# A change to a kernel

A Trainium2 kernel in raw Bass. Each change is traced through the code before it is run; then its result is given, and at the end why.

## The inputs

From the reference program:

~~~python
D_MODEL = 1024
BATCH = 1
SEQ = 1024
DEPTH = 1
N_META = 16
EPS = 1e-6
MLA_HEADS = 8
Q_LORA_RANK = 384
KV_LORA_RANK = 256
QK_NOPE_DIM = 128
QK_ROPE_DIM = 64
V_HEAD_DIM = 128
MLA_WIDTH = MLA_HEADS * V_HEAD_DIM
ROPE_THETA = 10000.0
Q_BLOCK = 128
HGRN_KEY_DIM = 128
HGRN_HEADS = D_MODEL // HGRN_KEY_DIM
HGRN_VAL_DIM = D_MODEL // HGRN_HEADS
HGRN_K_WIDTH = HGRN_HEADS * HGRN_KEY_DIM
HGRN_V_WIDTH = HGRN_HEADS * HGRN_VAL_DIM
CHUNK = 64
SUB_CHUNK = 16
N_SUB = CHUNK // SUB_CHUNK
HGRN_PAD = CHUNK - N_META
D_FF = -(-8 * D_MODEL // (3 * 256)) * 256
IN_SIZES = [Q_LORA_RANK, KV_LORA_RANK, QK_ROPE_DIM,
            HGRN_K_WIDTH, HGRN_K_WIDTH, HGRN_K_WIDTH, HGRN_V_WIDTH, HGRN_V_WIDTH,
            D_MODEL, D_MODEL]
IN_WIDTH = int(sum(IN_SIZES))
IN_SPLIT = [int(v) for v in np.cumsum(IN_SIZES)[:-1]]
kernel_name = "hybrid_mla_hgrn2_gated_encoder"
_drawn_inputs = setup_inputs
def setup_inputs(seed: int = 0) -> dict:
    key = jax.random.key(seed)
    ks = jax.random.split(key, 20)
    f32 = jnp.float32
    nrm = lambda k, shape, fan_in: jax.random.normal(k, shape, f32) * fan_in ** -0.5
    gain = lambda k, shape: 1.0 + 0.02 * jax.random.normal(k, shape, f32)
    return {
        "x": jax.random.normal(ks[0], (BATCH, SEQ, D_MODEL), f32),
        "meta_tokens": jax.random.normal(ks[1], (N_META, D_MODEL), f32),
        "g_mix_pre": gain(ks[2], (DEPTH, D_MODEL)),
        "w_in": nrm(ks[3], (DEPTH, D_MODEL, IN_WIDTH), D_MODEL),
        "g_cq": gain(ks[4], (DEPTH, Q_LORA_RANK)),
        "g_ckv": gain(ks[5], (DEPTH, KV_LORA_RANK)),
        "w_uq": nrm(ks[6], (DEPTH, Q_LORA_RANK, MLA_HEADS * (QK_NOPE_DIM + QK_ROPE_DIM)), Q_LORA_RANK),
        "w_ukv": nrm(ks[7], (DEPTH, KV_LORA_RANK, MLA_HEADS * (QK_NOPE_DIM + V_HEAD_DIM)), KV_LORA_RANK),
        "lb_logits": 0.1 * jax.random.normal(ks[8], (DEPTH + 1, 2, HGRN_K_WIDTH), f32),
        "g_hgrn": gain(ks[9], (DEPTH, HGRN_VAL_DIM)),
        "w_o": nrm(ks[10], (DEPTH, D_MODEL, D_MODEL), D_MODEL),
        "g_mix_post": gain(ks[11], (DEPTH, D_MODEL)),
        "g_ffn_pre": gain(ks[12], (DEPTH, D_MODEL)),
        "w_gate": nrm(ks[13], (DEPTH, D_MODEL, D_FF), D_MODEL),
        "w_up": nrm(ks[14], (DEPTH, D_MODEL, D_FF), D_MODEL),
        "w_down": nrm(ks[15], (DEPTH, D_FF, D_MODEL), D_FF),
        "g_ffn_post": gain(ks[16], (DEPTH, D_MODEL)),
    }
def setup_inputs(seed=0):
    import zlib
    import numpy as np
    out = dict(_drawn_inputs(seed))
    spreads = {}
    factors = {'meta_tokens': 2.798,
     'g_cq': 8.0,
     'g_ckv': 8.0,
     'lb_logits': 22.475,
     'g_hgrn': 25.128,
     'g_mix_post': 3.428,
     'g_ffn_pre': 3.474,
     'g_ffn_post': 17.473}
    for name, (base, spread) in spreads.items():
        noise = np.random.default_rng([zlib.crc32(name.encode()), seed]).standard_normal(out[name].shape)
        drawn = base * np.exp(spread * noise) if base else spread * noise
        out[name] = __import__('jax').numpy.asarray(drawn.astype(out[name].dtype))
    for name, factor in factors.items():
        out[name] = (out[name] * factor).astype(out[name].dtype)
    return out
~~~

## The kernel

This version passes the check below. Parts that the changes do not touch are left out, as marked.

~~~python
from contextlib import ExitStack
import numpy as np
import concourse.bass as bass
from concourse import mybir
F32 = mybir.dt.float32
F32R = mybir.dt.float32r
U32 = mybir.dt.uint32
ACT = mybir.ActivationFunctionType
ALU = mybir.AluOpType
AX = mybir.AxisListType
P = 128
D = 1024
SEQ = 1024
META = 16
L = SEQ + META
ROW = 64
LP = -(-L // ROW) * ROW
RAW = -(-6 * L // ROW) * ROW
EPS = 1e-6
KT = D // P
HEADS = 8
Q_RANK, KV_RANK, ROPE = 384, 256, 64
QT, KVT = Q_RANK // P, KV_RANK // P
# ... lines 24 to 30 left out
HALF = 512
# ... lines 32 to 36 left out
class At:
    def __init__(self, base, j=None, step=1):
        self.base, self.j, self.step = base, j, step
    def count(self, per, k, lag=0):
        n = (self.base - lag) * per + k
        return n if self.j is None else self.j * (per * self.step) + n
    def index(self):
        return self.base if self.j is None else self.j * self.step + self.base
class Signal:
    def __init__(self, sem, per):
        self.sem, self.per = sem, per
    def wait(self, eng, at, k, lag=0):
        n = at.count(self.per, k, lag)
        if at.j is None and n <= 0:
            return
        assert at.j is not None or n > 0
        eng.wait_ge(self.sem, n)
def three(pe, out, wh, wl, xh, xl, start, stop):
    pe.matmul(out, wh, xh, start=start, stop=False)
    pe.matmul(out, wh, xl, start=False, stop=False)
    return pe.matmul(out, wl, xh, start=False, stop=stop)
class Weights:
    def __init__(self, nc, t, sb):
        self.raw = sb("w_raw", [P, 2 * KT * P], F32)
# ... lines 61 to 63 left out
        self.hi, self.lo = (sb(f"w_{n}", [P, 2 * KT * P], F32R) for n in ("hi", "lo"))
        self.sem_in = [Signal(t.sem(f"w_in{i}"), 3 * 16) for i in range(2)]
        self.hi_done, self.lo_done = Signal(t.sem("w_hi_done"), 6), Signal(t.sem("w_lo_done"), 6)
# ... lines 67 to 78 left out
        def sb(name, shape, dt=F32):
            return c.enter_context(nc.sbuf_tensor(name, shape, dt))
# ... lines 81 to 94 left out
        bank = [c.enter_context(nc.psum_tensor(f"n_bank{i}", [P, HALF], F32)) for i in range(BANKS)]
        sum_bank = c.enter_context(nc.psum_tensor("n_sums", [P, HALF], F32))
        sem = t.sem
# ... lines 98 to 362 left out
        self.after = [sum(len(x) for x in chunks[:s + 1]) for s in range(6)]
# ... lines 364 to 395 left out
        def sb(name, shape, dt=F32):
            return c.enter_context(nc.sbuf_tensor(name, shape, dt))
        w_raw, w_hi, w_lo, w_in, w_hi_done, w_lo_done = weights.of_blocks()
        raw = {n: t.raw[:, s * L:s * L + (L if n == "ff" else SEQ)] for s, n in enumerate(IN_HGRN)}
# ... lines 400 to 415 left out
        bank = [c.enter_context(nc.psum_tensor(f"h_bank{i}", [P, HALF], F32)) for i in range(8)]
        ends_bank, in_bank, o_bank, u_bank = bank[4:8]
        def signal(name, per):
            return Signal(t.sem(name), per)
# ... lines 420 to 446 left out
        def place(dd, name, g=0):
# ... lines 448 to 802 left out
                def project(p, h, s):
                    made = projections(p)
                    w_lo_done.wait(pe, p, s + 1)
                    for i, (a, w) in enumerate(made.chunks[s]):
                        e = made.first(s) + i
                        same = [x for x in range(e) if made.banks[x] == made.banks[e]]
                        if same:
                            proj_copied.wait(pe, p, same[-1] + 1)
                        else:
                            last_use = max(x for x in range(N_PROJ) if OF_HEAD.banks[x] == made.banks[e])
                            proj_copied.wait(pe, p, last_use + 1, lag=1)
                        out = bank[made.banks[e]][:, 0:w]
                        for k in range(KT):
                            last = three(pe, out, w_hi[s % 2][:, k, :], w_lo[s % 2][:, k, :], hn_hi[:, k, a:a + w],
                                         hn_lo[:, k, a:a + w], k == 0, k == KT - 1)
                            if k == KT - 1:
                                last.then_inc(proj_done.sem, 1)
                            if h is not None:
                                for at, name, j in PE_STEPS:
                                    if at == e * KT + k:
                                        steps[name](h, j)
# ... lines 824 to 833 left out
def dram_block(x, i):
    return x[bass.ds(i, 1)].rearrange("a p k m -> (a p) k m")
LK = (TT + 1) * P
TAIL = HALF // 2
HEAD = L - TAIL
KEYS = [(0, 384), (384, HEAD - 384), (HEAD, TAIL)]
def key_at(a, w):
    a += LP - L if a >= HEAD else 0
    return slice(a, a + w)
STAGES = 3
class Latents:
    def __init__(self, t, weights, memory, semaphores):
        def sb(name, shape, dt=F32):
            return memory.enter_context(t.nc.sbuf_tensor(name, shape, dt))
        def signal(name, per):
            return Signal(semaphores.enter_context(t.nc.semaphore(name)), per)
        self.mixed_first = sb("mixed_first", [P, KT, HALF])
        with ExitStack() as place:
            self.mixed_parts = {x: place.enter_context(t.nc.sbuf_tensor(f"mixed_first_{x}", [P, KT, HALF], F32R))
# ... lines 853 to 859 stand in the diff
                        signal("aw_in", 16), signal("aw_hi_done", 1), signal("aw_lo_done", 1))
def latents(nc, t, lat):
    with ExitStack() as c:
        def sb(name, shape, dt=F32):
            return c.enter_context(nc.sbuf_tensor(name, shape, dt))
        stage = [sb(f"mv_stage{i}", [P, HALF]) for i in range(STAGES)]
        w_raw = [sb(f"lw_raw{i}", [P, KVT, HALF]) for i in range(2)]
        w_hi = [sb(f"lw_hi{i}", [P, KVT, HALF], F32R) for i in range(2)]
        w_lo = [sb(f"lw_lo{i}", [P, KVT, HALF], F32R) for i in range(2)]
        aw_raw, aw_hi, aw_lo, aw_in, aw_hi_done, aw_lo_done = lat.weights
        TILES = [("ckv", 0), ("ckv", 1), ("cq", 0), ("cq", 1), ("cq", 2)]
        width = {"ckv": L, "cq": SEQ, "kr": L}
        chunks = {"ckv": CHUNKS3, "cq": CHUNKS2}
        raw = {x: t.raw[:, s * L:s * L + width[x[0]]] for s, x in enumerate(LATENTS)}
        square = {x: sb(f"l_square_{x[0]}{x[1]}", [P, width[x[0]]]) for x in TILES}
        rs = {n: sb(f"rs_{n}", [P, width[n]]) for n in ("ckv", "cq")}
        hi, lo = ({n: lat.parts[n, x] for n in ("ckv", "cq")} for x in ("hi", "lo"))
        turned = sb("kr_turned", [P, L])
        bank = [c.enter_context(nc.psum_tensor(f"l_bank{i}", [P, HALF], F32)) for i in range(8)]
        sum_banks = {"cq": bank[3:5], "ckv": bank[5:8]}
        sem = t.sem
        w_in, table_in = [sem(f"lw_in{i}") for i in range(2)], sem("table_in")
        w_hi_done, w_lo_done = sem("lw_hi_done"), sem("lw_lo_done")
# ... lines 883 to 885 left out
        scaled, hi_done, lo_done = ([{n: sem(f"{e}_{n}") for n in width} for e in ("scaled", "hi_done", "lo_done")])
# ... lines 887 to 891 left out
        with nc.Block() as block:
# ... lines 893 to 897 left out
                sp.dma_start(aw_raw[:], t.d["w_head"][0]).then_inc(aw_in.sem, 16)
# ... lines 899 to 915 left out
            def _(act):
# ... lines 917 to 946 left out
                for u in range(len(units)):
                    value_copy(u)
                    if u % 2 and u // 2 < QT:
                        latent_hi("cq", u // 2)
                    if u == 2:
                        weight_hi(1)
# ... lines 953 to 959 stand in the diff
            @block.vector
            def _(dve):
                for x in BY_DVE:
                    dve.tensor_tensor(square[x][:], raw[x], raw[x], ALU.mult).then_inc(squared[x], 1)
                dve.wait_ge(table_in, 16)
                dve.tensor_tensor(turned[:], raw["kr", 0], lat.table[:], ALU.mult).then_inc(turned_done, 1)
                for n, tiles in (("ckv", KVT), ("cq", QT)):
# ... lines 967 to 969 left out
                    for i in range(tiles):
                        dve.wait_ge(hi_done[n], i + 1)
                        dve.wait_ge(scaled[n], i + 1)
                        dve.scalar_tensor_tensor(out=lo[n][:, i, 0:width[n]], in0=raw[n, i], scalar=t.gain(n, i),
                                                 in1=hi[n][:, i, 0:width[n]].bitcast(F32), op0=ALU.mult,
# ... lines 975 to 983 stand in the diff
                    for i in range(tiles):
# ... lines 985 to 1006 left out
def attention_heads(nc, t, weights, lat, used):
    with ExitStack() as c:
        def sb(name, shape, dt=F32):
            return c.enter_context(nc.sbuf_tensor(name, shape, dt))
        rec = [sb(f"rec{i}", [P, HALF]) for i in range(2)]
        mixed_second = sb("mixed_second", [P, HALF])
# ... lines 1013 to 1023 stand in the diff
        LAST = L - P
# ... lines 1025 to 1030 stand in the diff
        turned_lo = [sb(f"prob_lo{i}", [P, HALF], F32R) for i in range(RING)]
# ... lines 1032 to 1057 stand in the diff
                                                                            "p_done"))
        turn_done, p_hi, p_lo, pv_done = (signal(n, 2 * TILES) for n in ("turn_done", "p_hi", "p_lo", "pv_done"))
        gated, mix_done = signal("gated", 2), signal("mix_done", 2)
# ... lines 1061 to 1074 left out
        with nc.Block() as block:
            @block.sync
# ... lines 1077 to 1088 stand in the diff
                        sp.dma_start(v_raw[:, 0:TT, :], t.d_mv[:, 0:TT, bass.ts(hp, P)]).then_inc(v_in.sem, 16)
                        sp.dma_start(v_raw[META_AT:P, TT, :],
                                     t.d_mv[0:META, TT, bass.ts(hp, P)]).then_inc(v_in.sem, 16)
                    if h is not None:
                        hh = h.index()
                        for i in range(2):
                            mix_done.wait(sp, h, i + 1, lag=1)
                            cols = slice(i * HALF, (i + 1) * HALF)
                            sp.dma_start(gate[i][:], dram_head(t.d_ga, hh)[:, cols]).then_inc(gate_in[i].sem, 16)
                            sp.dma_start(rec[i][:], dram_head(t.d_r, hh)[:, cols]).then_inc(gate_in[i].sem, 16)
# ... lines 1099 to 1105 stand in the diff
                iterations(sp, both)
            @block.gpsimd
            def _(pool):
                pool.memset(minus_scale[:], -SM_SCALE).then_inc(cleared, 1)
# ... lines 1110 to 1122 stand in the diff
                    pool.tensor_tensor(v["lo", par][:], v_raw, v["hi", par][:].bitcast(F32), ALU.subtract
# ... lines 1124 to 1129 stand in the diff
                            else:
                                weights(p, 2)
                        if cur is not None and (p is not None or cur[1] == 0):
# ... lines 1133 to 1135 left out
                            pool.tensor_tensor(mixed(x, i), mixed(x, i), rec[i][:].unsqueeze(1), ALU.add
                                               ).then_inc(mix_done.sem, 1)
                iterations(pool, both)
            @block.scalar
            def _(act):
# ... lines 1141 to 1147 stand in the diff
                        par = p.base % 2
                        piece_done.wait(act, p, i + 1)
# ... lines 1150 to 1162 stand in the diff
                    pv_done.wait(act, p, 0, lag=1)
                    act.copy(v["hi", par][:], v_raw).then_inc(v_hi_done.sem, 1)
# ... lines 1165 to 1181 left out
                def split_high(k):
                    if k == 0:
                        piece_done.wait(act, At(HEADS - 1), NP_)
                    mix_done.wait(act, At(k), 1)
                    act.copy(lat.mixed_parts["hi"][:, k, :], lat.mixed_first[:, k, :]).then_inc(first_hi, 1)
                def segment(cur, nxt, p, which):
# ... lines 1188 to 1200 stand in the diff
                            if 2 * j + 3 < TILES:
# ... lines 1202 to 1204 left out
                        if j == 1 and p is not None:
                            if which == 0:
# ... lines 1207 to 1223 stand in the diff
                        return
                    for which, (cur, nxt) in enumerate(segments(p, h)):
                        segment(cur, nxt, p, which)
                iterations(act, both)
            @block.vector
# ... lines 1229 to 1256 stand in the diff
                    head_done.wait(dve, x, e + 1)
# ... lines 1258 to 1288 left out
                def split_low(k):
                    dve.wait_ge(first_hi, k + 1)
                    dve.tensor_tensor(lat.mixed_parts["lo"][:, k, :], lat.mixed_first[:, k, :],
                                      lat.mixed_parts["hi"][:, k, :].bitcast(F32), ALU.subtract).then_inc(first_lo, 1)
                def segment(cur, nxt, p, which):
                    last = p is None
# ... lines 1295 to 1305 stand in the diff
                        if cur is not None:
                            low(cur, 2 * j + 2)
                        if nxt is not None:
                            find_shift(nxt, j)
                        if cur is not None and 2 * j + 3 < TILES:
                            low(cur, 2 * j + 3)
                        if nxt is not None and j:
# ... lines 1313 to 1318 stand in the diff
                        h, i = cur
                        pv_done.wait(dve, h, (i + 1) * TILES)
                        gate_in[i].wait(dve, h, 32)
                        if i:
# ... lines 1323 to 1340 stand in the diff
                        begin(p)
# ... lines 1342 to 1346 left out
            def _(pe):
                def project(p, i):
                    _, first_w, n, of, a, w, out = PIECES[i]
                    if i == 0:
# ... lines 1351 to 1378 stand in the diff
                    qs = slice(j * P, (j + 1) * P)
                    for n, (q, k) in enumerate((("hi", "hi"), ("hi", "lo"), ("lo", "hi"))):
# ... lines 1381 to 1410 stand in the diff
                def turn(cur, k):
                    h, i = cur
                    p_lo.wait(pe, h, i * TILES + k - 1)
# ... lines 1414 to 1420 left out
                def multiply(cur, k, p=None):
                    h, i = cur
                    par = h.base % 2
# ... lines 1424 to 1431 stand in the diff
                          k == TILES - 1).then_inc(pv_done.sem, 1)
                def segment(cur, nxt, p, which):
# ... lines 1434 to 1444 stand in the diff
                        if cur is not None:
# ... lines 1446 to 1452 stand in the diff
                            multiply(cur, 2 * j + 1)
# ... lines 1454 to 1475 stand in the diff
                        return
                    for which, (cur, nxt) in enumerate(segments(p, h)):
# ... lines 1478 to 1480 left out
def output_and_ffn(nc, t, weights, mixed_first, mixed_out, last_mixed, last_rec):
    with ExitStack() as c:
        def sb(name, shape, dt=F32):
            return c.enter_context(nc.sbuf_tensor(name, shape, dt))
# ... lines 1485 to 1487 left out
        MP_ = KT // 2
        DIRECT = 4
# ... lines 1490 to 1494 left out
        w_raw, w_hi, w_lo = weights.blocks()
# ... lines 1496 to 1499 left out
        in_first = {x: sb(f"ffn_in0_{x}", [P, KT, HALF], F32R) for x in ("hi", "lo")}
# ... lines 1501 to 1507 left out
        in_second = {x: sb(f"ffn_in1_{x}", [P, KT, HALF], F32R) for x in ("hi", "lo")}
# ... lines 1509 to 1512 left out
        t_parts = {x: sb(f"t_{x}", [P, 4, MP_, HALF], F32R) for x in ("hi", "lo")}
        bank = [c.enter_context(nc.psum_tensor(f"f_bank{i}", [P, HALF], F32)) for i in range(8)]
# ... lines 1515 to 1558 left out
        sem = t.sem
        w_in = [sem(f"fw_in{i}") for i in range(2)]
        w_hi_done, w_lo_done, w_used = sem("fw_hi_done"), sem("fw_lo_done"), sem("fw_used")
        OUT_BLOCKS = 2 * KT
        TILES = 2 * DIRECT
# ... lines 1564 to 2019 left out
                    dve.tensor_tensor(in_second["lo"][:, k, :], mixed_raw[:, k, :], in_second["hi"][:, k, :].bitcast(F32),
                                      ALU.subtract).then_inc(m_lo, 1)
# ... lines 2022 to 2037 left out
                    dve.tensor_tensor(ffn_in[s]["lo"][:, m, :], n[s][:, m, :], ffn_in[s]["hi"][:, m, :].bitcast(F32),
                                      ALU.subtract).then_inc(n_lo, 1)
# ... lines 2040 to 2063 left out
                    dve.tensor_tensor(t_parts["lo"][:, i], t_raw[i], t_parts["hi"][:, i].bitcast(F32), ALU.subtract
                                      ).then_inc(t_lo_done, 1)
# ... lines 2066 to 2086 left out
                    dve.tensor_tensor(hidden("lo", s, f), hidden_raw(s, f), hidden("hi", s, f).bitcast(F32), ALU.subtract
                                      ).then_inc(hid_lo, 1)
# ... lines 2089 to 2286 left out
                def project(b, between=(None, None)):
                    s = b // KT
                    if b:
                        pe.wait_ge(w_lo_done, b)
                    if b >= 2:
                        pe.wait_ge(o_squared, b - 1)
                    for k in range(KT):
                        if b == KT:
                            pe.wait_ge(m_lo, k + 1)
                        last = three(pe, bank[b % 2][:], w_hi[b % 2][:, k, :], w_lo[b % 2][:, k, :],
                                     mixed[s]["hi"][:, k, :], mixed[s]["lo"][:, k, :], k == 0, k == KT - 1)
                        if k == between[0]:
                            between[1]()
                    last.then_inc(o_done, 1)
# ... lines 2301 to 2407 left out
    def sem(self, name):
        handle = self.sems.enter_context(self.nc.semaphore(name))
        self.taken.append(handle)
        return handle
# ... lines 2412 to 2414 left out
    def const(self, name):
        i = [n for n, _ in CONSTS].index(name)
        return self.consts[:, i * P:(i + 1) * P]
# ... lines 2418 to 2428 left out
    parts = [np.ones((P, P)), s == q, s % 64 == q % 64, s <= q, s > q]
    return np.ascontiguousarray(np.concatenate([np.asarray(x, np.float32) for x in parts], axis=1))
# ... lines 2431 to 2434 left out
    cos, sin = np.cos(ang), np.sin(ang)
    return np.ascontiguousarray(np.concatenate([cos, cos, -sin, sin], axis=0).astype(np.float32))
def bass_hybrid_encoder_layer(nc, d, out):
    with ExitStack() as ctx:
# ... lines 2439 to 2443 left out
        t.d_mixed = nc.dram_tensor("mixed", (HEADS, P, HALF), F32, kind="Internal").ap()
# ... lines 2445 to 2454 left out
        ctx.enter_context(nc.sbuf_tensor("to_row", [P, 40], F32))
        weights = Weights(nc, t, lambda name, shape, dt: ctx.enter_context(nc.sbuf_tensor(name, shape, dt)))
        with nc.sbuf_tensor("raw", [P, RAW], F32) as raw:
            t.raw = raw
            with nc.sbuf_tensor("hn_hi", [P, KT, LP], F32R) as hi, nc.sbuf_tensor("hn_lo", [P, KT, LP], F32R) as lo, \
# ... lines 2460 to 2472 left out
def moving_last(w, n, m):
    return np.asarray(w).reshape(n, P, m).transpose(1, 0, 2)
def lay_out(x, meta_tokens, g_mix_pre, w_in, g_cq, g_ckv, w_uq, w_ukv, lb_logits, g_hgrn, w_o, g_mix_post,
# ... lines 2476 to 2480 left out
    at = np.cumsum([0, Q_RANK, KV_RANK, ROPE] + [D] * 7)
# ... lines 2482 to 2485 left out
    swap = np.concatenate([np.arange(ROPE), np.arange(ROPE // 2, ROPE), np.arange(ROPE // 2)])
    kr = moving_last(w[:, col["kr"] + swap], KT, P)
# ... lines 2488 to 2497 stand in the diff
    a["w_v"] = w_v.reshape(P, KVT, 2, HALF).transpose(2, 0, 1, 3)
    tiles = lambda m, n, k: np.stack([moving_last(np.asarray(m)[:, i * P:(i + 1) * P], k, P) for i in range(n)])
# ... lines 2500 to 2506 left out
    a["gains"] = np.concatenate([
        columns(g_mix_pre[0], KT), columns(g_cq[0], QT), columns(g_ckv[0], KVT), columns(g_hgrn[0], 1),
# ... lines 2509 to 2514 stand in the diff
    from concourse.bass_utils import run_bass_kernel_spmd
# ... lines 2516 to 2523 left out
~~~

## The check

Each version is built for the chip and then run in the instruction-level simulator with its race detector on. The run must end, and the outputs must be finite and agree with the reference within bounds. A version can fail by a data race, a semaphore race, a deadlock, NaN or inf, wrong values, a read of memory that it has not written, or a refusal by the build. The simulator fills memory that was never written with NaN and refuses most reads of bytes that still belong to an earlier tile.

## Change 1, to the kernel above

~~~diff
--- before.py
+++ after.py
@@ -853,7 +853,9 @@
                                 for x in ("hi", "lo")}
         self.parts = {(n, x): sb(f"{n}_{x}", [P, k, w], F32R)
                       for n, k, w in (("cq", QT, SEQ), ("ckv", KVT, LK)) for x in ("hi", "lo")}
-        self.kr = sb("kr_pair", [P, LP], F32R)
+        self.kr = {"hi": sb("kr_hi", [P, LP], F32R)}
+        with ExitStack() as place:
+            self.kr["lo"] = place.enter_context(t.nc.sbuf_tensor("kr_lo", [P, LP], F32R))
         self.table = sb("rope_table", [P, LP])[:, 0:L]
         self.values_out = [semaphores.enter_context(t.nc.semaphore(f"mv_out{i}")) for i in range(STAGES)]
         self.weights = (*(x[0] for x in weights.blocks()),
@@ -953,7 +955,7 @@
                     if u == 6:
                         for x, (a, w) in enumerate(KEYS):
                             act.wait_ge(folded, x + 1)
-                            act.copy(lat.kr[:, key_at(a, w)], bank[x][:, 0:w]).then_inc(hi_done["kr"], 1)
+                            act.copy(lat.kr["hi"][:, key_at(a, w)], bank[x][:, 0:w]).then_inc(hi_done["kr"], 1)
                     if u == 8:
                         act.wait_ge(aw_in.sem, 16)
                         act.copy(aw_hi[:], aw_raw[:]).then_inc(aw_hi_done.sem, 1)
@@ -975,9 +977,9 @@
                                                  op1=ALU.subtract).then_inc(lo_done[n], 1)
                 for x, (a, w) in enumerate(KEYS):
                     dve.wait_ge(hi_done["kr"], x + 1)
-                    low = slice(P - ROPE, P)
-                    dve.tensor_tensor(lat.kr[low, key_at(a, w)], bank[x][low, 0:w],
-                                      lat.kr[low, key_at(a, w)].bitcast(F32), ALU.subtract).then_inc(lo_done["kr"], 1)
+                    dve.tensor_tensor(lat.kr["lo"][:, key_at(a, w)], bank[x][:, 0:w],
+                                      lat.kr["hi"][:, key_at(a, w)].bitcast(F32), ALU.subtract
+                                      ).then_inc(lo_done["kr"], 1)
             @block.tensor
             def _(pe):
                 for n, tiles in (("ckv", KVT), ("cq", QT)):
@@ -1013,11 +1015,10 @@
         both_parts = ("hi", "lo")
         cq, ckv = ({x: lat.parts[n, x] for x in both_parts} for n in ("cq", "ckv"))
         kr = lat.kr
-        table = lat.table
         w_raw, w_hi, w_lo, w_in, w_hi_done, w_lo_done = lat.weights
         q_nope = {(x, i): sb(f"q_nope_{x}{i}", [P, HALF], F32R) for x in both_parts for i in range(2)}
         gate, *rope_parts = weights.halves_of_second()
-        q_rope = {(x, i): rope_parts[n][i] for n, x in enumerate(both_parts) for i in range(2)}
+        q_rope = {(b, i): rope_parts[b][i] for b in range(2) for i in range(2)}
         q_turned = sb("q_turned", [P, HALF])
         k_nope = {(x, i): sb(f"k_nope_{x}{i}", [P, LP], F32R) for x in both_parts for i in range(2)}
         TILES, QS = TT + 1, HALF // P
@@ -1025,6 +1026,7 @@
         META_AT = P - META
         v_raw = t.raw[:, QS * L:QS * L + TILES * P].rearrange("p (k m) -> p k m", k=TILES)
         v = {(x, i): sb(f"v_{x}{i}", [P, TILES, P], F32R) for x in both_parts for i in range(2)}
+        q_swapped = t.raw[:, QS * L + TILES * P:QS * L + TILES * P + HALF]
         prob = [t.raw[:, 0:QS * L].rearrange("p (j k) -> p j k", j=QS), sb("prob1", [P, QS, L])]
         RING = 3
         turned_hi = [sb(f"prob_hi{i}", [P, HALF], F32R) for i in range(RING)]
@@ -1032,26 +1034,39 @@
         top, top_tail, shift = ([sb(f"{n}{i}", [P, QS]) for i in range(2)] for n in ("top", "top_tail", "shift"))
         sums, sums_tail, inv = ([sb(f"{n}{i}", [P, QS]) for i in range(2)] for n in ("sums", "sums_tail", "inv"))
         minus_scale = sb("minus_scale", [P, 1])
+        q_raw = sb("q_raw", [P, HALF])
+        turn_table = [sb(f"turn_table{i}", [P, SEQ]) for i in range(2)]
         def mixed(h, i):
             return mixed_second[:].unsqueeze(1) if i else lat.mixed_first[:, bass.ds(h.index(), 1), :]
         s_bank = [c.enter_context(nc.psum_tensor(f"a_scores{i}", [P, 2 * HALF], F32)) for i in range(2)]
         bank = [c.enter_context(nc.psum_tensor(f"a_bank{i}", [P, HALF], F32)) for i in range(4)]
         tail_bank, turn_bank, o_bank = bank[0], bank[1:3], bank[3]
         first, second = s_bank[0][:, 0:HALF], s_bank[0][:, HALF:2 * HALF]
-        PIECES = [("k", 2 * QT, KVT, ckv, a, w, out) for (a, w), out in zip(KEYS, (first, second, tail_bank[:]))]
-        for i in range(2):
-            PIECES.append((f"nope{i}", 0, QT, cq, i * HALF, HALF, first))
-            PIECES.append((f"rope{i}", QT, QT, cq, i * HALF, HALF, second))
+        K, NOPE, ROPES = (first_w for first_w in (QT, 0, QT + KVT))
+        keys_of = [("k", K, KVT, ckv, a, w, out) for (a, w), out in zip(KEYS, (first, first, tail_bank[:]))]
+        nope_of = [("nope", NOPE, QT, cq, i * HALF, HALF, second) for i in range(2)]
+        PIECES = [keys_of[0], nope_of[0], keys_of[1], keys_of[2], nope_of[1]]
         NP_ = len(PIECES)
-        OF_SEGMENT = (range(5), range(5, 7))
-        BY_ACT = [i for i, piece in enumerate(PIECES) if not piece[0].startswith("rope")]
+        OF_SEGMENT = (range(4), range(4, 5))
+        SWAPS = [slice(i * ROPE // 2, (i + 1) * ROPE // 2) for i in range(4)]
+        ROWS = [slice(b * ROPE, (b + 1) * ROPE) for b in range(2)]
+        def even(p):
+            return p is not None and p.base % 2 == 0
+        def pair(p):
+            return At(p.base // 2, p.j, 1)
+        def after(p):
+            return At(p.base + 1, p.j, p.step)
+        def width_of(p):
+            return KT if even(p) else QT + KVT
         def signal(name, per):
             return Signal(t.sem(name), per)
         cleared = t.sem("attention_cleared")
         v_in, v_hi_done, v_lo_done = signal("av_in", 32), signal("av_hi_done", 1), signal("av_lo_done", 1)
-        piece_done, piece_hi, piece_read = (signal("a_piece", NP_), signal("a_piece_hi", len(BY_ACT)),
-                                            signal("a_read", NP_))
-        fold_done, fold_hi, fold_lo = signal("fold_done", 2), signal("fold_hi", 2), signal("fold_lo", 2)
+        piece_done, piece_hi, piece_read = (signal(n, NP_) for n in ("a_piece", "a_piece_hi", "a_read"))
+        rope_done, rope_raw, rope_cos, rope_swapped = (signal("rope_done", 2), signal("rope_raw", 2),
+                                                       signal("rope_cos", 2), signal("rope_swapped", 8))
+        rope_added, rope_hi, rope_lo = signal("rope_added", 2), signal("rope_hi", 4), signal("rope_lo", 4)
+        turns_in = t.sem("turns_in")
         head_done, s_done = signal("s_head_done", 2 * QS), signal("s_done", 2 * QS)
         top_done, shift_done = signal("top_done", 4 * QS), signal("shift_done", 2 * QS)
         exp_done, sum_done, inv_done, p_done = (signal(n, 2 * QS) for n in ("exp_done", "sum_done", "inv_done",
@@ -1077,12 +1092,14 @@
             def _(sp):
                 for s in used:
                     sp.sem_clear(s)
+                for i in range(2):
+                    sp.dma_start(turn_table[i][:], t.d["turns"][i]).then_inc(turns_in, 16)
                 def both(p, h):
                     if p is not None:
                         v_hi_done.wait(sp, p, 1, lag=1)
                         v_lo_done.wait(sp, p, 1, lag=1)
                         if p.j is None and p.base == 0:
-                            sp.wait_ge(cleared, 4)
+                            sp.wait_ge(cleared, 2)
                             for n, out in enumerate(lat.values_out):
                                 sp.wait_ge(out, 16 * len(range(n, 2 * (TT + 1), STAGES)))
                         hp = p.index()
@@ -1099,7 +1116,9 @@
                     if p is not None:
                         w_hi_done.wait(sp, p, 1)
                         w_lo_done.wait(sp, p, 1)
-                        sp.dma_start(w_raw[:], dram_block(t.d["w_head"], p.index() + 1)).then_inc(w_in.sem, 16)
+                        n = width_of(after(p))
+                        sp.dma_start(w_raw[:, 0:n, :], dram_block(t.d["w_head"], p.index() + 1)[:, 0:n, :]
+                                     ).then_inc(w_in.sem, 16)
                     if p is not None and h is not None:
                         mix_done.wait(sp, h, 2)
                         sp.dma_start(dram_head(t.d_mixed, hh), mixed_second[:]).then_inc(mixed_out.sem, 16)
@@ -1110,13 +1129,22 @@
                 pool.wait_ge(cleared, 1)
                 pool.memset(v_raw[:, TT, :], 0.0).then_inc(cleared, 1)
                 pool.wait_ge(cleared, 2)
-                for half in range(2):
-                    pool.memset(q_rope["lo", half][ROPE:P, :].bitcast(F32), 0.0).then_inc(cleared, 1)
-                pool.wait_ge(cleared, 4)
+                pool.wait_ge(turns_in, 32)
                 def weights(at, k):
                     w_hi_done.wait(pool, at, k)
-                    pool.tensor_tensor(w_lo[:], w_raw[:], w_hi[:].bitcast(F32), ALU.subtract
+                    n = width_of(after(at))
+                    pool.tensor_tensor(w_lo[:, 0:n, :], w_raw[:, 0:n, :], w_hi[:, 0:n, :].bitcast(F32), ALU.subtract
                                        ).then_inc(w_lo_done.sem, 1)
+                def swap(p, half):
+                    rope_raw.wait(pool, pair(p), half + 1)
+                    rope_added.wait(pool, pair(p), half)
+                    for to, rows in enumerate(SWAPS):
+                        src = SWAPS[to ^ 1]
+                        rope_swapped.wait(pool, pair(p), 4 * half + to)
+                        pool.tensor_tensor(q_swapped[rows, :], q_raw[src, :],
+                                           turn_table[1][src, half * HALF:(half + 1) * HALF], ALU.mult
+                                           ).then_inc(rope_swapped.sem, 1)
+                    rope_swapped.wait(pool, pair(p), 4 * half + 4)
                 def values(p):
                     par = p.base % 2
                     v_hi_done.wait(pool, p, 1)
@@ -1124,6 +1152,12 @@
                                        ).then_inc(v_lo_done.sem, 1)
                 def both(p, h):
                     for which, (cur, nxt) in enumerate(segments(p, h)):
+                        if even(p):
+                            if cur is not None:
+                                mix_done.wait(pool, h, which)
+                            elif which:
+                                v_lo_done.wait(pool, p, 1)
+                            swap(p, which)
                         if p is not None:
                             if which == 0:
                                 values(p)
@@ -1141,7 +1175,9 @@
                 def weights(at, k):
                     w_in.wait(act, at, 16 * k)
                     piece_done.wait(act, at, NP_ * (k - 1))
-                    act.copy(w_hi[:], w_raw[:]).then_inc(w_hi_done.sem, 1)
+                    rope_done.wait(act, pair(at), 2)
+                    n = width_of(after(at))
+                    act.copy(w_hi[:, 0:n, :], w_raw[:, 0:n, :]).then_inc(w_hi_done.sem, 1)
                 def piece(p, i):
                     name, _, _, _, a, w, src = PIECES[i]
                     if name == "k":
@@ -1150,13 +1186,20 @@
                         s_done.wait(act, p, 0, lag=1)
                         act.copy(k_nope["hi", par][:, key_at(a, w)], src[:, 0:w]).then_inc(piece_hi.sem, 1)
                         return
-                    half = int(name[-1])
+                    half = a // HALF
                     s_done.wait(act, p, (half + 1) * QS, lag=1)
                     piece_done.wait(act, p, i + 1)
                     act.copy(q_nope["hi", half][:], src).then_inc(piece_hi.sem, 1)
-                def fold_high(p, half):
-                    fold_done.wait(act, p, half + 1)
-                    act.copy(q_rope["hi", half][:], o_bank[:]).then_inc(fold_hi.sem, 1)
+                def raw_rope(p, half):
+                    rope_done.wait(act, pair(p), half + 1)
+                    rope_swapped.wait(act, pair(p), 4 * half)
+                    rope_cos.wait(act, pair(p), half)
+                    act.copy(q_raw[:], o_bank[:]).then_inc(rope_raw.sem, 1)
+                def rope_high(p, half):
+                    rope_added.wait(act, pair(p), half + 1)
+                    for b in range(2):
+                        s_done.wait(act, p, (half + 1) * QS, lag=2 - b)
+                        act.copy(q_rope[b, half][ROWS[b], :], q_turned[ROWS[b], :]).then_inc(rope_hi.sem, 1)
                 def values(p):
                     par = p.base % 2
                     v_in.wait(act, p, 32)
@@ -1188,13 +1231,12 @@
                     last = p is None
                     if p is not None:
                         for i in OF_SEGMENT[which]:
-                            if i in BY_ACT:
-                                piece(p, i)
+                            piece(p, i)
+                    if even(p):
+                        raw_rope(p, which)
                     if cur is not None:
                         high(cur, 0)
                         high(cur, 1)
-                    if p is not None:
-                        fold_high(p, which)
                     for j in range(QS):
                         if cur is not None:
                             high(cur, 2 * j + 2)
@@ -1207,17 +1249,22 @@
                                 values(p)
                             else:
                                 weights(p, 2)
+                        if j == 2 and even(p):
+                            rope_high(p, which)
                         if last:
                             split_high(which * QS + j)
                 def begin(p):
-                    for i in BY_ACT:
+                    raw_rope(p, 0)
+                    for i in range(NP_):
                         piece(p, i)
+                    rope_high(p, 0)
+                    raw_rope(p, 1)
                     values(p)
-                    for half in range(2):
-                        fold_high(p, half)
                     weights(p, 2)
                     for j in range(QS):
                         softmax((p, 0), j)
+                        if j == 2:
+                            rope_high(p, 1)
                 def both(p, h):
                     if h is None:
                         begin(p)
@@ -1229,28 +1276,31 @@
             def _(dve):
                 def piece(p, i):
                     name, _, _, _, a, w, src = PIECES[i]
-                    if i in BY_ACT:
-                        piece_hi.wait(dve, p, BY_ACT.index(i) + 1)
+                    piece_hi.wait(dve, p, i + 1)
                     if name == "k":
                         par = p.base % 2
                         dve.tensor_tensor(k_nope["lo", par][:, key_at(a, w)], src[:, 0:w],
                                           k_nope["hi", par][:, key_at(a, w)].bitcast(F32),
                                           ALU.subtract).then_inc(piece_read.sem, 1)
                         return
-                    half = int(name[-1])
-                    if name.startswith("nope"):
-                        dve.tensor_tensor(q_nope["lo", half][:], src, q_nope["hi", half][:].bitcast(F32),
-                                          ALU.subtract).then_inc(piece_read.sem, 1)
-                    else:
-                        piece_done.wait(dve, p, i + 1)
-                        fold_done.wait(dve, p, half)
-                        dve.tensor_tensor(q_turned[:], src, table[:, a:a + w],
-                                          ALU.mult).then_inc(piece_read.sem, 1)
-                def fold_low(p, half):
-                    fold_hi.wait(dve, p, half + 1)
-                    dve.tensor_tensor(q_rope["lo", half][0:ROPE, :], o_bank[0:ROPE, :],
-                                      q_rope["hi", half][0:ROPE, :].bitcast(F32), ALU.subtract
-                                      ).then_inc(fold_lo.sem, 1)
+                    half = a // HALF
+                    dve.tensor_tensor(q_nope["lo", half][:], src, q_nope["hi", half][:].bitcast(F32),
+                                      ALU.subtract).then_inc(piece_read.sem, 1)
+                def rope_by_cos(p, half):
+                    rope_raw.wait(dve, pair(p), half + 1)
+                    rope_lo.wait(dve, pair(p), 2 * half)
+                    dve.tensor_tensor(q_turned[:], q_raw[:], turn_table[0][:, half * HALF:(half + 1) * HALF],
+                                      ALU.mult).then_inc(rope_cos.sem, 1)
+                def rope_add(p, half):
+                    rope_swapped.wait(dve, pair(p), 4 * (half + 1))
+                    rope_cos.wait(dve, pair(p), half + 1)
+                    dve.tensor_tensor(q_turned[:], q_turned[:], q_swapped, ALU.add).then_inc(rope_added.sem, 1)
+                def rope_low(p, half):
+                    for b in range(2):
+                        rope_hi.wait(dve, pair(p), 2 * half + b + 1)
+                        dve.tensor_tensor(q_rope[b, half][ROWS[1 - b], :], q_turned[ROWS[b], :],
+                                          q_rope[b, half][ROWS[b], :].bitcast(F32), ALU.subtract
+                                          ).then_inc(rope_lo.sem, 1)
                 def find_top(nxt, j):
                     x, i = nxt
                     e = i * QS + j
@@ -1295,11 +1345,11 @@
                     if p is not None:
                         for i in OF_SEGMENT[which]:
                             piece(p, i)
+                    if even(p):
+                        rope_by_cos(p, which)
                     if cur is not None:
                         low(cur, 0)
                         low(cur, 1)
-                    if p is not None:
-                        fold_low(p, which)
                     for j in range(QS):
                         if nxt is not None:
                             find_top(nxt, j)
@@ -1313,6 +1363,10 @@
                             normalize(nxt, j - 1)
                         if nxt is not None and j == QS - 1:
                             normalize(nxt, j)
+                        if even(p) and j == 1:
+                            rope_add(p, which)
+                        if even(p) and j == QS - 1:
+                            rope_low(p, which)
                         if last:
                             split_low(which * QS + j)
                     if cur is not None:
@@ -1323,18 +1377,24 @@
                             mixed_out.wait(dve, h, 16, lag=1)
                         dve.tensor_tensor(mixed(h, i), o_bank[:].unsqueeze(1), gate[i][:].unsqueeze(1), ALU.mult
                                           ).then_inc(gated.sem, 1)
-                dve.wait_ge(cleared, 4)
+                dve.wait_ge(cleared, 2)
+                dve.wait_ge(turns_in, 32)
                 def begin(p):
+                    rope_by_cos(p, 0)
                     for i in range(NP_ - 1):
                         piece(p, i)
-                    fold_low(p, 0)
+                    rope_add(p, 0)
                     piece(p, NP_ - 1)
-                    fold_low(p, 1)
+                    rope_low(p, 0)
+                    rope_by_cos(p, 1)
                     for j in range(QS):
                         find_top((p, 0), j)
                         find_shift((p, 0), j)
                         if j:
                             normalize((p, 0), j - 1)
+                        if j == 1:
+                            rope_add(p, 1)
+                    rope_low(p, 1)
                     normalize((p, 0), QS - 1)
                 def both(p, h):
                     if h is None:
@@ -1351,28 +1411,27 @@
                         w_lo_done.wait(pe, p, 1)
                         exp_done.wait(pe, p, QS - 1, lag=1)
                     elif i == 2:
+                        piece_read.wait(pe, p, 1)
+                    elif i == 3:
                         exp_done.wait(pe, p, QS, lag=1)
-                    elif i == 3:
-                        piece_read.wait(pe, p, 1)
                     elif i == 4:
+                        exp_done.wait(pe, p, 2 * QS - 1, lag=1)
                         piece_read.wait(pe, p, 2)
-                    elif i == 5:
-                        exp_done.wait(pe, p, 2 * QS - 1, lag=1)
-                        piece_read.wait(pe, p, 4)
-                    elif i == 6:
-                        piece_read.wait(pe, p, 5)
                     for k in range(n):
                         last = three(pe, out[:, 0:w], w_hi[:, first_w + k, :], w_lo[:, first_w + k, :],
                                      of["hi"][:, k, a:a + w], of["lo"][:, k, a:a + w], k == 0, k == n - 1)
                     last.then_inc(piece_done.sem, 1)
-                def fold(p, half, cur):
-                    piece_read.wait(pe, p, 5 + 2 * half)
-                    fold_lo.wait(pe, p, half)
+                def project_rope(p, half, cur):
+                    w_lo_done.wait(pe, p, 1)
                     if cur is not None:
                         h, i = cur
                         gated.wait(pe, h, i)
-                    pe.matmul(o_bank[:], t.const("fold"), q_turned[:], start=True, stop=True
-                              ).then_inc(fold_done.sem, 1)
+                    rope_raw.wait(pe, pair(p), half)
+                    cols = slice(half * HALF, (half + 1) * HALF)
+                    for k in range(QT):
+                        last = three(pe, o_bank[:], w_hi[:, ROPES + k, :], w_lo[:, ROPES + k, :], cq["hi"][:, k, cols],
+                                     cq["lo"][:, k, cols], k == 0, k == QT - 1)
+                    last.then_inc(rope_done.sem, 1)
                 def nope_terms(nxt, j, out, a, w):
                     x, i = nxt
                     par = x.base % 2
@@ -1381,30 +1440,34 @@
                         pe.matmul(out, q_nope[q, i][:, qs], k_nope[k, par][:, key_at(a, w)], start=(n == 0), stop=False)
                 def rope_terms(nxt, j, out, a, w):
                     x, i = nxt
-                    qs = slice(j * P, (j + 1) * P)
-                    pe.matmul(out, q_rope["hi", i][:, qs], kr[:, key_at(a, w)], start=False, stop=False)
-                    return pe.matmul(out, q_rope["lo", i][:, qs], kr[:, key_at(a, w)], start=False, stop=True)
+                    q = q_rope[x.base % 2, i][:, j * P:(j + 1) * P]
+                    pe.matmul(out, q, kr["hi"][:, key_at(a, w)], start=False, stop=False)
+                    return pe.matmul(out, q, kr["lo"][:, key_at(a, w)], start=False, stop=True)
                 def parts_of(j):
                     return ((s_bank[j % 2][:, 0:HALF], 0, HALF), (s_bank[j % 2][:, HALF:HEAD], HALF, HEAD - HALF))
                 def score_head(nxt, j, p):
                     x, i = nxt
                     exp_done.wait(pe, x, i * QS + j - 1)
                     if j == 0:
-                        if p is not None:
-                            piece_read.wait(pe, p, 7 if i == 0 else 5)
+                        if p is None:
+                            piece_read.wait(pe, x, NP_)
                         else:
-                            piece_read.wait(pe, x, 4 + 2 * i)
+                            piece_read.wait(pe, p, 3 if i else 4)
                     parts = parts_of(j)
-                    for part in parts:
-                        nope_terms(nxt, j, *part)
+                    nope_terms(nxt, j, *parts[0])
+                    if j == 0 and i == 0:
+                        piece_read.wait(pe, x, NP_)
+                    nope_terms(nxt, j, *parts[1])
                     if j == 0:
-                        fold_lo.wait(pe, x, i + 1)
+                        rope_lo.wait(pe, pair(x), 2 * i + 2)
                     for part in parts:
                         last = rope_terms(nxt, j, *part)
                     last.then_inc(head_done.sem, 1)
-                def score_tail(nxt, j):
+                def score_tail(nxt, j, p):
                     x, i = nxt
                     exp_done.wait(pe, x, i * QS + j)
+                    if j == 0 and p is not None:
+                        piece_read.wait(pe, p, 4)
                     part = (tail_bank[:, j % 2 * TAIL:(j % 2 + 1) * TAIL], HEAD, TAIL)
                     nope_terms(nxt, j, *part)
                     rope_terms(nxt, j, *part).then_inc(s_done.sem, 1)
@@ -1424,8 +1487,8 @@
                     if k == 0:
                         v_lo_done.wait(pe, h, 1)
                         gated.wait(pe, h, i)
-                        if p is not None:
-                            fold_lo.wait(pe, p, i + 1)
+                        if even(p):
+                            rope_raw.wait(pe, pair(p), i + 1)
                     p_lo.wait(pe, h, i * TILES + k + 1)
                     three(pe, o_bank[:], v["hi", par][:, k, :], v["lo", par][:, k, :],
                           turned_hi[k % RING][:], turned_lo[k % RING][:], k == 0,
@@ -1434,11 +1497,11 @@
                     if p is not None:
                         for i in OF_SEGMENT[which]:
                             project(p, i)
+                    if even(p):
+                        project_rope(p, which, cur)
                     if cur is not None:
                         turn(cur, 0)
                         turn(cur, 1)
-                    if p is not None:
-                        fold(p, which, cur)
                     for j in range(QS):
                         if nxt is not None:
                             score_head(nxt, j, p)
@@ -1446,7 +1509,7 @@
                             turn(cur, 2 * j + 2)
                             multiply(cur, 2 * j, p)
                         if nxt is not None:
-                            score_tail(nxt, j)
+                            score_tail(nxt, j, p)
                         if cur is not None:
                             if 2 * j + 3 < TILES:
                                 turn(cur, 2 * j + 3)
@@ -1454,22 +1517,13 @@
                     if cur is not None:
                         multiply(cur, TILES - 1)
                 def begin(p):
-                    for i in range(NP_ - 1):
+                    project_rope(p, 0, None)
+                    for i in range(NP_):
                         project(p, i)
-                    fold(p, 0, None)
-                    project(p, NP_ - 1)
-                    first_part, second_part = parts_of(0)
-                    piece_read.wait(pe, p, NP_ - 1)
-                    nope_terms((p, 0), 0, *first_part)
-                    fold(p, 1, None)
-                    nope_terms((p, 0), 0, *second_part)
-                    for part in (first_part, second_part):
-                        last = rope_terms((p, 0), 0, *part)
-                    last.then_inc(head_done.sem, 1)
-                    score_tail((p, 0), 0)
-                    for j in range(1, QS):
+                    project_rope(p, 1, None)
+                    for j in range(QS):
                         score_head((p, 0), j, p)
-                        score_tail((p, 0), j)
+                        score_tail((p, 0), j, p)
                 def both(p, h):
                     if h is None:
                         begin(p)
@@ -2488,10 +2542,12 @@
     a["w_hgrn"] = np.stack([block(n, h) for h in range(HEADS) for n in IN_HGRN]
                            + [kr if n == "kr" else block(n, i) for n, i in LATENTS])
     uq, ukv = np.asarray(w_uq[0]), np.asarray(w_ukv[0])
+    pair = np.arange(ROPE)
+    rope_of = lambda h: np.concatenate([h * (P + ROPE) + P + pair, (h + 1) * (P + ROPE) + P + pair])
     a["w_head"] = np.stack([np.concatenate([
         moving_last(uq[:, h * (P + ROPE):h * (P + ROPE) + P], QT, P),
-        moving_last(uq[:, h * (P + ROPE) + P + swap], QT, P),
-        moving_last(ukv[:, h * 2 * P:h * 2 * P + P], KVT, P)], axis=1) for h in range(HEADS)]
+        moving_last(ukv[:, h * 2 * P:h * 2 * P + P], KVT, P),
+        moving_last(uq[:, rope_of(h - h % 2)], QT, P)], axis=1) for h in range(HEADS)]
         + [moving_last(np.asarray(w_o[0])[:, 0:P], KT, P)])
     w_v = np.concatenate([moving_last(ukv[:, h * 2 * P + P:h * 2 * P + 2 * P], KVT, P)
                                for h in range(HEADS)], axis=2)
@@ -2509,6 +2565,8 @@
         columns(g_mix_post[0], KT), columns(g_ffn_pre[0], KT), columns(g_ffn_post[0], KT),
         np.full((P, 1), EPS, np.float32)], axis=1)
     a["consts"], a["rope"] = constants(), rope_table()
+    cos, sin = a["rope"][0:ROPE // 2, 0:SEQ], a["rope"][P - ROPE // 2:, 0:SEQ]
+    a["turns"] = np.stack([np.concatenate([cos] * 4), np.concatenate([sin, -sin] * 2)])
     return {k: np.ascontiguousarray(v) for k, v in a.items()}
 def kernel(**inputs):
     import concourse.bacc as bacc
~~~

### Trace

1. Hunks in order.
- `Latents`: `kr` becomes `kr["hi"]` and `kr["lo"]`; `kr_lo` is allocated in an `ExitStack` that closes at once.
- `latents`: act writes `kr["hi"]`; dve writes `kr["lo"]` on 128 partitions.
- Attention buffers: `q_rope` is keyed by (head parity, half). New are `q_swapped` in `t.raw`, `q_raw` and `turn_table[0..1]`.
- `PIECES` goes from 7 to 5 with new banks. `fold_*` signals give way to `rope_*` signals counted per pair, plus `turns_in`.
- sp: two table DMAs, `cleared` 4→2, weight DMA of width `width_of`.
- pool: `q_rope` memsets removed, `swap` added.
- act: `raw_rope`, `rope_high`, a `rope_done` wait in `weights`.
- dve: `rope_by_cos`, `rope_add`, `rope_low`.
- pe: `project_rope` into `o_bank`, new waits in `project`, `score_head`, `score_tail`, `multiply`.
- Host: `w_head` reordered, `turns` added.

2. Does `kr_lo` collide? After release, the next allocation is `self.table`, also `[P, LP]` of 4 bytes, so the two probably share bytes. In `latents` the table's reader increments `turned_done`; the fold matmul behind `folded` is left out, and `hi_done["kr"]` follows `folded`. `kr["lo"]` is written after `dve.wait_ge(hi_done["kr"], x + 1)`. The attention read of `table` is removed. The printed lines show no later table read.

3. Space: growth is `q_raw` 2 KiB plus `turn_table` 2×4 KiB, 10 KiB per partition; the total cannot be formed. `q_swapped` spans 4·1040 + 9·128 = 5312 to 5824, inside `RAW` = 6272.

4. Operands. `swap` reads `q_raw[src]` and `turn_table[1][src]` from one start partition and writes another quadrant. `rope_low` reads both inputs at `ROWS[b]`. The Trainium skill, "VectorE: DVE Perf Modes", says the back end compares the start partitions of the SBUF inputs; these agree. For a GpSimd output in another quadrant the Trainium skill does not say; this stays open. Pool touches no PSUM.

5. Arithmetic. For `to`=0 the result is x2·table rows 32–63 = −sin·x2; for `to`=1 it is x1·sin. With cos this is the rotation. `q_rope[b]` holds hi and lo of head b in opposite 64-row halves, and `kr` holds the folded key in both halves, so the two matmuls give (qh+ql)(kh+kl). Weight offsets: nope 0, K = 3, ROPES = 5, matching the host order 3+2+3 = 8.

6. Segments. `segments` is left out. The old wait `7 if i == 0 else 5` implies which=0: cur=(h,0), nxt=(h,1); which=1: cur=(h,1), nxt=(p,0), with h = p−1. `pair(p)` for p = 2j+2 counts from (j+1)·per; for odd heads it gives the pair of p−1.

7. Score banks. Pieces 0 and 2 use `first`, 1 and 4 use `second`, 3 uses `tail_bank`. Piece 2 waits `piece_read` 1, piece 4 waits `piece_read` 2. In which=0 `score_head` waits `piece_read` 3, covering pieces 0–2; `score_tail` waits 4 for the tail. In which=1 part 0 waits 4 and part 1 waits `NP_`. For `q_nope` half 1 the earlier `piece_read.wait(pe, x, NP_)` at i=0 covers it. Piece 0 waits `exp_done` lag 1 count 3, the last use of `s_bank[0]` by (h,0); piece 3 waits count 4; piece 4 waits count 7. These close.

8. `o_bank`. `project_rope` waits `gated` (h, i) and `rope_raw` (pair, half); `multiply` at k=0 waits `rope_raw` i+1. In `begin`, the first `multiply` of head 0 comes after `score_head` waits in that segment; it follows `p_lo`, hence act's `high`, issued after `raw_rope(0,1)`. The stronger link is `rope_lo` 4, waited at `score_head` j=0 just before `multiply(cur, 0)`; it descends from `rope_raw` 2.

9. `q_raw`, `q_turned`, `q_swapped`, for p=2 (pair 1). `raw_rope(2,0)` waits `rope_swapped` 8 and `rope_cos` 2, the readers of pair 0 half 1. `rope_by_cos(2,0)` waits `rope_lo` 4; each `rope_lo` followed its `rope_hi`, so act's reads of `q_turned` are done. `swap(2,0)` waits `rope_added` 2. `rope_add` waits `rope_swapped` 12 and `rope_cos` 3. For p=6, half 1: 24+8 = 32 and 6+2 = 8, the final counts. `rope_low` reads `q_turned` through `rope_hi`, which follows `rope_added`. Tables: pool and dve wait `turns_in` 32, the full count.

10. Overwriting `q_rope`. `rope_high(2,0)` waits `s_done` 4 (head 0 half 0) and 12 (head 1 half 0). `rope_high(2,1)` waits 8 and 16; (1,1) is scored in p=2 which=0, so 16 is reached. `rope_low` inherits these waits through `rope_hi`. Readers: `score_head` waits `rope_lo` pair·4 + 2i+2. For (2,0): 6, produced in p=2 which=0. For (2,1): 8, produced at the end of p=2 which=1.

11. Weights. act `weights(p,2)` waits `w_in` for block p+1, `piece_done` 5 and `rope_done` pair 2 before overwriting `w_hi`. Pool follows `w_hi_done`. p=0 loads 5 tiles, p=1 loads 8, p=7 loads 8 of `w_o`. Head 1 reads tiles 0–4 only; the sp DMA waits `w_hi_done` and `w_lo_done` count p+1.

12. Deadlock in `begin(0)`? pe `project_rope(0,0)` → act `raw_rope` → dve cos and pool `swap(0,0)`. Pool `values(0)` then blocks until act `values`. dve `rope_add(0,0)` needs only swap 0. act `rope_high(0,0)` follows, then `raw_rope(0,1)` needs `rope_done` 2, which needs `rope_raw` 1 only. pe `score_head` waits `rope_lo` 2, given by `rope_low(0,0)`. `swap(0,1)` waits `v_lo_done` 1 and `rope_raw` 2, both ahead of dve's `rope_add(0,1)` at j=1. `rope_high(0,1)` at act j=2 needs that add, and `rope_low(0,1)` comes after `find_shift(3)`, which needs nothing later. This assumes `segments(0, None)` yields two entries, as `weights(p, 2)` on pool already requires.

13. Deadlock at p=2? which=0: pool waits `mix_done` (h=1, 0) = 2, its own add for (0,1). `swap(2,0)` needs `raw_rope`, which needs `gated` 2 from the previous segment. dve reaches `rope_add` at j=1; act `rope_high` at j=2 waits `s_done` 12, long past; `rope_low` is at j=3. which=1: `mix_done` (1,1) = 3 is the add for (1,0), whose guard `p is not None` holds in which=0. Pool order is then `swap(2,1)`, `weights`; act `weights` at j=1 needs `rope_done` 4, issued at the segment start. No cycle appears.

14. Semaphore counts. `cleared` now totals 2, waited at 2 by sp, pool and dve. Each `rope_*` signal has one incrementing engine; the four `rope_swapped` increments are each separated by a wait on the previous one. The `turns_in` DMAs follow the `sem_clear` loop over `used`, and `turns_in` is taken inside `attention_heads`. The removed memsets took `cleared` 3–4 with them; no zero rows are needed now, as step 5 shows all 128 rows written.

15. Weighing. No printed line gives a certain fault. Possible ones, in order of meeting: build refusal for space or the cross-quadrant pool write; the shared bytes of `kr_lo` and the table; a pool ordering resting on omitted lines. The riskiest new access is the overwrite of `q_rope[1, 1]`, closed by `s_done.wait(act, p, (half + 1) * QS, lag=2 - b)`. The version is expected to pass.

Verdict before the run: it passes the check (chance of passing: 66 in 100).

### Result

The version passed the check. It also gave the right result on a Trainium2 chip.

## Why change 1 passed

A near version failed with a data race:

~~~text
PsumBankConflict: PSUM bank conflict (core 0): DVE READ(a_bank3) and the earlier Activation READ(a_bank3) both use PSUM bank 7, partitions 0-31, and nothing orders them: the earlier instruction is Activation instruction #612 and engine DVE is only synchronized with Activation instructions through #611.
Prior Instruction I-5632 : ACT TensorCopy wait:S[rope_done]>=1 out=[dt.float32@q_raw_set:[[512, 128], [1, 512]]] in=[dt.float32@a_bank3_set:[[512, 128], [1, 512]]]  update:S[rope_raw]++1
[cut]
~~~

From that version to this one (the hunks that bear on the fault; 2 others are left out):

~~~diff
--- before.py
+++ after.py
@@ -1188,4 +1194,5 @@
                     rope_done.wait(act, pair(p), half + 1)
                     rope_swapped.wait(act, pair(p), 4 * half)
+                    rope_cos.wait(act, pair(p), half)
                     act.copy(q_raw[:], o_bank[:]).then_inc(rope_raw.sem, 1)
                 def rope_high(p, half):
@@ -1281,7 +1288,7 @@
                                       ALU.subtract).then_inc(piece_read.sem, 1)
                 def rope_by_cos(p, half):
-                    rope_done.wait(dve, pair(p), half + 1)
+                    rope_raw.wait(dve, pair(p), half + 1)
                     rope_lo.wait(dve, pair(p), 2 * half)
-                    dve.tensor_tensor(q_turned[:], o_bank[:], turn_table[0][:, half * HALF:(half + 1) * HALF],
+                    dve.tensor_tensor(q_turned[:], q_raw[:], turn_table[0][:, half * HALF:(half + 1) * HALF],
                                       ALU.mult).then_inc(rope_cos.sem, 1)
                 def rope_add(p, half):
@@ -1421,5 +1428,4 @@
                         gated.wait(pe, h, i)
                     rope_raw.wait(pe, pair(p), half)
-                    rope_cos.wait(pe, pair(p), half)
                     cols = slice(half * HALF, (half + 1) * HALF)
                     for k in range(QT):
@@ -1484,5 +1490,4 @@
                         if even(p):
                             rope_raw.wait(pe, pair(p), i + 1)
-                            rope_cos.wait(pe, pair(p), i + 1)
                     p_lo.wait(pe, h, i * TILES + k + 1)
                     three(pe, o_bank[:], v["hi", par][:, k, :], v["lo", par][:, k, :],
~~~

The fragile place is `o_bank` after `project_rope`, because ScalarE and VectorE both need its result. The rule comes from the Trainium skill, "PSUM — Partial Sum Buffer": two engines must not access one bank × 32-partition quadrant at once, even when both only read. The message applies the same rule.

In the near version both readers waited on one count. I-5632 is `act.copy(q_raw[:], o_bank[:])`, waiting on `rope_done` 1. `rope_by_cos` also waited on `rope_done` and read `o_bank[:]`. That is likely the DVE read of `a_bank3`; the message is cut before naming it. Nothing ordered the two reads.

The same `act.copy` stands in the passing version as the projection's sole PSUM reader. `rope_by_cos` reads `q_raw[:]` in SBUF, after `rope_raw.wait(dve, pair(p), half + 1)`. This gives `q_raw` a second reader, so `raw_rope` gains `rope_cos.wait(act, pair(p), half)` before overwriting it. TensorE drops its two `rope_cos` waits, since `rope_raw` alone now frees the bank.

VectorE still reads `o_bank` for the gate product. That read waits on `pv_done`. For even `p`, `multiply` waits on `rope_raw`; for head 0 `score_head` waits on `rope_lo` 4. The next `project_rope` waits on `gated`. The near version on a chip: not run.

The trace in hindsight. Steps 8 and 9 decided it, though step 8 never tested two readers of `o_bank`, and step 15 named `q_rope[1, 1]` as riskiest.

False:
- Step 8, "In `begin`, the first `multiply`": `begin` issues none; it comes in `segment`.
- Step 12, "needs only swap 0": `rope_add(0,0)` also waits on `rope_cos` 1.
- Step 12, "needs `rope_raw` 1 only": it also waits on `w_lo_done` 1 and follows pieces waiting on `piece_read` 1 and 2.

The result settles the doubts on space and on `kr_lo` sharing bytes with the table. The chip run settles the cross-quadrant pool write for this kernel. Steps 2, 3, 6, 12 and 13 rested on left-out lines or guesses: the fold matmul, `TT`, `segments`, `find_shift`.

To carry over. When a change sends one PSUM result to both ScalarE and VectorE, check that a semaphore orders the two reads; waiting on the same producer count does not. If the second engine reads an SBUF copy instead, check that the copy's writer waits for that reader before overwriting it.
